# A change to a kernel

A Trainium2 kernel in Tile. Each change is traced through the code before it is run; then its result is given, and at the end why.

## The inputs

From the reference program:

~~~python
D_MODEL = 1024
BATCH = 1
SEQ = 1024
DEPTH = 1
CTX_LEN = 256
GRID_W = 64
D_MIX = 1024
HEAD_DIM = 64
N_Q_HEADS = 8
N_KV_HEADS = 2
Q_PER_KV = N_Q_HEADS // N_KV_HEADS
D_ATTN = N_Q_HEADS * HEAD_DIM
D_KV = N_KV_HEADS * HEAD_DIM
N_GM_GROUPS = 8
GM_GROUP_DIM = 64
D_GM = N_GM_GROUPS * GM_GROUP_DIM
CHUNK = 128
Q_BLOCK = 128
D_IN = D_ATTN + 2 * D_KV + 2 * D_GM
ROPE_THETA = 10000.0
N_EXPERTS = 16
CAPACITY_FACTOR = 2
EXPERT_FF = 2048
EPS = 1e-6
kernel_name = "hybrid_gqa_gmlp_ecmoe_dit_layer"
_drawn_inputs = setup_inputs
def setup_inputs(seed: int = 0) -> dict:
    key = jax.random.key(seed)
    ks = jax.random.split(key, 21)
    f32 = jnp.float32
    L = DEPTH
    def nrm(k, shape, s):
        return jax.random.normal(k, shape, f32) * s
    return {
        "x": nrm(ks[0], (BATCH, SEQ, D_MODEL), 1.0),
        "c": nrm(ks[1], (BATCH, D_MODEL), 1.0),
        "ctx": nrm(ks[2], (BATCH, CTX_LEN, D_MODEL), 1.0),
        "c_ctx": nrm(ks[3], (D_MODEL,), 1.0),
        "w_mod": nrm(ks[4], (L, D_MODEL, 6 * D_MODEL), D_MODEL ** -0.5),
        "b_mod": nrm(ks[5], (L, 6 * D_MODEL), 0.02),
        "g_mix": 1.0 + nrm(ks[6], (L, D_MODEL), 0.02),
        "g_ffn": 1.0 + nrm(ks[7], (L, D_MODEL), 0.02),
        "w_in": nrm(ks[8], (L, D_MODEL, D_IN), D_MODEL ** -0.5),
        "q_gain": 1.0 + nrm(ks[9], (L, HEAD_DIM), 0.02),
        "k_gain": 1.0 + nrm(ks[10], (L, HEAD_DIM), 0.02),
        "v_gain": 1.0 + nrm(ks[11], (L, D_GM), 0.02),
        "w_s": nrm(ks[12], (L, N_GM_GROUPS, CHUNK, CHUNK), CHUNK ** -0.5),
        "b_s": 1.0 + nrm(ks[13], (L, N_GM_GROUPS, CHUNK), 0.02),
        "w_out": nrm(ks[14], (L, D_MIX, D_MODEL), D_MIX ** -0.5),
        "w_router": nrm(ks[15], (L, D_MODEL, N_EXPERTS), D_MODEL ** -0.5),
        "w1": nrm(ks[16], (L, N_EXPERTS, D_MODEL, EXPERT_FF), D_MODEL ** -0.5),
        "w3": nrm(ks[17], (L, N_EXPERTS, D_MODEL, EXPERT_FF), D_MODEL ** -0.5),
        "w2": nrm(ks[18], (L, N_EXPERTS, EXPERT_FF, D_MODEL), EXPERT_FF ** -0.5),
        "g_final": 1.0 + nrm(ks[19], (D_MODEL,), 0.02),
    }
def setup_inputs(seed=0):
    import zlib
    import numpy as np
    out = dict(_drawn_inputs(seed))
    spreads = {}
    factors = {'ctx': 4.481,
     'g_mix': 2.947,
     'g_ffn': 2.778,
     'q_gain': 8.0,
     'k_gain': 8.0,
     'v_gain': 4.111,
     'b_s': 3.405,
     'g_final': 2.832}
    for name, (base, spread) in spreads.items():
        noise = np.random.default_rng([zlib.crc32(name.encode()), seed]).standard_normal(out[name].shape)
        drawn = base * np.exp(spread * noise) if base else spread * noise
        out[name] = __import__('jax').numpy.asarray(drawn.astype(out[name].dtype))
    for name, factor in factors.items():
        out[name] = (out[name] * factor).astype(out[name].dtype)
    return out
~~~

## The kernel

This version passes the check below. Parts that the changes do not touch are left out, as marked.

~~~python
from contextlib import ExitStack
from itertools import chain
import concourse.bass as bass
import concourse.tile as tile
from concourse import mybir
from concourse._compat import with_exitstack
F32 = mybir.dt.float32
F32R = mybir.dt.float32r
BF = mybir.dt.bfloat16
I32 = mybir.dt.int32
AF = mybir.ActivationFunctionType
OP = mybir.AluOpType
AX = mybir.AxisListType
PSUM = bass.MemoryType.PSUM
P = 128
D = 1024
S = 1024
CTX = 256
NT = S // P
NC = CTX // P
NK = NT + NC
DJ = D // P
HD = 64
NQ = 8
NKV = 2
QPK = NQ // NKV
NE = 16
CAP = 128
FF = 2048
EPS = 1e-6
BIG = 4096.0
def rows(ap, r0, nr, c0, nc_):
    w = ap.shape[-1]
    return bass.AP(tensor=ap.tensor, offset=ap.offset + r0 * w + c0,
                   ap=[[w, P], [P * w, nr // P], [1, nc_]])
def bcast(ap, n):
    return bass.AP(tensor=ap.tensor, offset=ap.offset, ap=[[0, P], [1, n]])
@with_exitstack
def layer(ctx: ExitStack, tc: tile.TileContext, a, out, dbg=None):
    nc = tc.nc
    dbg = dbg or {}
    def pool(name, bufs=1, side=None, **kw):
        return tc.alloc_tile_pool(name=name, bufs=bufs, side=side, reuse_waits="tile", **kw)
# ... lines 44 to 48 left out
    def w_pair():
        return [[whl.tile([P, 2, 512], F32R, name=n) for n in ("whi", "wlo")] for _ in range(2)]
    def w_part(pair, jj):
        return [w[:, jj % 2, :] for w in pair[jj // 2]]
    ident = consts.tile([P, P], F32, name="ident")
# ... lines 54 to 56 left out
    sel4 = consts.tile([4, 2], F32, name="sel4")
    nc.vector.tensor_add(sel4, ident[:4, 0:2], ident[:4, 2:4])
    mhalf = consts.tile([P, 20], F32, name="mhalf")
    nc.vector.memset(mhalf, -0.5)
    junk = consts.tile([P, 1], F32, name="junk")
    onec = consts.tile([P, 1], F32, name="onec")
    nc.vector.memset(onec, 1.0)
    def rsqrt_mean(dst, ss, n, w):
        nc.vector.tensor_scalar(dst, ss, 1.0 / n, EPS, op0=OP.mult, op1=OP.add)
        nc.gpsimd.tensor_tensor(dst, dst, mhalf[:, :w], op=OP.pow)
    NV = 32 + 48 + 8
    colv = consts.tile([P, NV], F32, name="colv")
    csil = consts.tile([P, DJ, 2], F32, name="csil")
    c4 = consts.tile([P, DJ, 4], F32R, name="c4")
    modc = consts.tile([P, 16, 2], F32, name="modc")
    modl = consts.tile([P, 32], F32, name="modl")
    B1, B2 = modc[:, 0:8, :], modl[:, 8:16]
    G1 = consts.tile([P, DJ, 2], F32, name="G1")
    G2 = consts.tile([P, DJ], F32, name="G2")
    wr = consts.tile([P, DJ, NE], F32, name="wr")
    brow = consts.tile([P, NE], F32, name="brow")
    affs = consts.tile([P, NT, NE], F32, name="affs")
    gate = consts.tile([P, NE], F32, name="gate")
    idx = consts.tile([P, NE], I32, name="idx")
    mixp = pool("mixp")
    HA = [mixp.tile([P, 2, DJ, P], F32R, name=f"H{i}") for i in range(2)]
    gms = pool("gms")
    def gm_tile(dt):
        return gms.tile([P, 4096], dt, name="gm")
    kvp = pool("kvp")
    K1 = kvp.tile([P, NKV, NK * P], F32R, name="K1")
    V = kvp.tile([P, NK * NKV, HD], F32, name="V")
    cosG, sinG = (kvp.tile([P, NT, 2, 32], F32, name=n) for n in ("cosG", "sinG"))
    QD = [kvp.tile([P, NQ, 2, HD], F32, name="qd")]
    pa = pool("pa", 1)
    HL = [kvp.tile([P, 4, DJ, P], F32R, name="HL0")]
    def h1_tiles(dt):
        return [kvp.tile([P, 4, DJ, P], dt, name=n) for n in ("HL1", "HH1")]
    def h_part(w, t):
        return (HA[t // 2][:, t % 2] if t < 4 else HH1[:, t - 4]) if w == 0 else HL[t // 4][:, t % 4]
# ... lines 97 to 100 left out
    vecs = xs.tile([NV, P], F32, name="vecs")
# ... lines 102 to 104 left out
    pv = psA.tile([P, 512], F32, name="tp", bufs=3)
# ... lines 106 to 109 left out
    def split_to(hi, lo, src, eng=None):
        nc.scalar.copy(hi, src)
        (eng or nc.vector).tensor_tensor(lo, src, hi.bitcast(F32), op=OP.subtract)
    XS = {}
    gm4 = gm_tile(F32)
    def x_load(kt):
        XS[kt] = gm4[:, (kt - 4) * D:(kt - 3) * D] if 4 <= kt < 8 else xs.tile(
            [P, D], F32, name="x", bufs=4)
        nc.sync.dma_start(XS[kt], a["x"][kt * P:(kt + 1) * P, :] if kt < NT else
                          a["ctx"][(kt - NT) * P:(kt - NT + 1) * P, :])
    def x_prep(kt):
        x = XS[kt]
        jk = xs.tile([P, D], BF, name="jk")
        r = xs.tile([P, 1], F32, name="r", bufs=3)
        nc.scalar.activation(jk, x, AF.Square, accum_out=r)
        rsqrt_mean(r, r, D, 1)
        yield
        nc.vector.tensor_scalar(x, x, r, None, op0=OP.mult)
        yield
    def x_steps(kts):
        gs = [x_prep(kt) for kt in kts]
        next(gs[0])
        for g, g2 in zip(gs, gs[1:] + [iter(())]):
            next(g2, None)
            yield
            next(g)
            yield
    def modulate(g, n, j):
        i = 1 if g == 2 else 0
        pt = psA.tile([P, 512], F32, name="tp", bufs=3)[:, :n * P]
        for t in range(n):
            nc.tensor.transpose(pt[:, t * P:(t + 1) * P], XS[g * 4 + t][:, j * P:(j + 1) * P], ident)
        h = xs.tile([P, 512], F32, name="h", bufs=2)[:, :n * P]
# ... lines 143 to 149 left out
    def kv_group(g, side, steps):
        n = 2 if g == 2 else 4
        ps = [psA.tile([P, 512], F32, name="pj", bufs=4) for _ in range(n)]
        modulate(g, n, 0)
        modulate(g, n, 1)
        for j in range(DJ):
            if j + 2 < DJ:
                modulate(g, n, j + 2)
            for t in range(n):
# ... lines 159 to 162 left out
                nc.tensor.matmul(ps[t][:, :256], hl, wkv[j // 4][0][:, j % 4, :], start=False, stop=(j == DJ - 1))
            for _ in range(steps):
                next(side, None)
        for t in range(n):
            kt = g * 4 + t
            nc.scalar.copy(kraw[:, kt], ps[t][:, :128].rearrange("p (g d) -> p g d", g=NKV))
            nc.scalar.copy(V[:, kt * NKV:(kt + 1) * NKV], ps[t][:, 128:256].rearrange("p (g d) -> p g d", g=NKV))
    pm1 = psA.tile([P, 512], F32, name="pk", bufs=1)[:, :32].rearrange("p (b i) -> p b i", i=2)
    wraw = [rawp.tile([P, 4, 512], F32, name="raw") for _ in range(2)]
# ... lines 172 to 174 left out
    wraw += [rawp.tile([P, 4, 512], F32, name="raw") for _ in range(2)]
    CB = (2, 3, 0, 1)
    def mod_load(n):
        nc.sync.dma_start(wraw[n], rows(a["w_mod"], n % 2 * 512, 512, CB[n // 2] * 512, 512))
    def mod_rows(n):
        jh = n % 2
        if jh == 0:
            XS["pr"] = psA.tile([P, 512], F32, name="pj", bufs=4)
# ... lines 183 to 191 left out
    def mod_columns(n, pr):
        mr = xs.tile([P, 512], F32, name="h", bufs=2)[:4]
        nc.vector.tensor_copy(mr, pr[:4, :])
        for b in range(4):
            nc.tensor.matmul(pm1[:, CB[n] * 4 + b, :], mr[:, b * P:(b + 1) * P], sel4, start=True, stop=True)
# ... lines 197 to 208 left out
    for n in range(8):
        mod_rows(n)
        if n == 2:
            pv = psA.tile([P, 512], F32, name="tp", bufs=3)
# ... lines 213 to 240 left out
    wraw = [rawp.tile([P, 4, 512], F32, name="raw") for _ in range(2)]
# ... lines 242 to 244 left out
    def w_steps():
        for jh in range(2):
            for jj in range(4):
                split_to(*w_part(wb[jh], jj), wraw[jh][:, jj, :], nc.gpsimd)
                yield
    wkv = [[w.rearrange("p a b -> p (a b)").rearrange("p (j c) -> p j c", j=4) for w in h] for h in wkv]
    cosT, sinT = (pa.tile([P, NT, 32], F32, name=n) for n in ("cosT", "sinT"))
    qgb = pa.tile([P, 2, 32], F32, name="qgb")
    kgb = pa.tile([P, HD], F32, name="kgb")
    vgb = pa.tile([P, 512], F32, name="vgb")
    wsT = pa.tile([P, 8, P], F32, name="wsT")
    kraw = pa.tile([P, NK, NKV, HD], F32, name="kraw")
# ... lines 257 to 264 left out
    HHC = gmc[:, 0]
# ... lines 266 to 273 left out
    wsr = pq_.tile([P, 8, P], F32, name="kr")
    nc.sync.dma_start(wsr, a["w_s"].rearrange("g i j -> i g j"))
    NS = 3 * NT
    C0 = (768 + 512, 768, 0)
    plan = {}
    def at(s, k, f, *args):
        plan.setdefault((s, k), []).append((f, args))
    wst = [wb, [None, None], [None, None]]
    wrest = rawp.tile([P, 4, 512], F32, name="raw")
    def w_load(n, jh, jj):
        r0 = jh * 512 + jj * P
        nc.sync.dma_start(wrest[:, jj, :], a["w_in"][r0:r0 + P, C0[n]:C0[n] + 512])
    def w_split(n, jh, jj):
        if jj == 0:
            wst[n][jh] = w_pair()
        split_to(*w_part(wst[n][jh], jj), wrest[:, jj, :], nc.vector if jh and jj % 2 == 0 else nc.gpsimd)
# ... lines 290 to 296 left out
    wg = rawp.tile([P, 4, 512], F32, name="raw")
    gs = {}
    def g_load(n):
        if n < 64:
            cb, j = divmod(n, DJ)
            nc.sync.dma_start(wg[:, n % 4, :], a["w_mod"][j * P:(j + 1) * P, 2048 + cb * 512:2560 + cb * 512])
    def g_unit(n):
        cb, j = divmod(n, DJ)
        if n < 64:
            if j == 0:
                gs[cb] = pq_.tile([P, 512], F32, name="g", bufs=2)
# ... lines 308 to 312 left out
        if j == 2 and cb:
            gs["pm"] = psA.tile([P, 512], F32, name="pk", bufs=1)
# ... lines 315 to 330 left out
    def k_norm(step):
        kv = kraw.rearrange("p t g d -> p (t g) d")
        if step == 0:
            ks["big"] = pq_.tile([P, NK, NKV, HD], F32, name="big")
            ks["ss"] = pq_.tile([P, NK * NKV], F32, name="kss")
            nc.scalar.activation(ks["big"], kraw, AF.Square)
        big, ss = ks["big"], ks["ss"]
        if step == 1:
            nc.vector.tensor_reduce(out=ss, in_=big.rearrange("p t g d -> p (t g) d"), axis=AX.X, op=OP.add)
            rsqrt_mean(ss, ss, HD, NK * NKV)
        if step == 2:
            nc.vector.tensor_tensor(kv, kv, ss.unsqueeze(2).to_broadcast([P, NK * NKV, HD]), op=OP.mult)
        if step == 3:
            nc.vector.tensor_tensor(kv, kv, kgb[:, None, :].to_broadcast([P, NK * NKV, HD]), op=OP.mult)
        if step == 4:
            ks["kr"] = pq_.tile([P, NT, NKV * 2, 32], F32, name="kr")
# ... lines 347 to 359 left out
    def k_pair(t2, step):
        if step == 0:
            kd = ks["kd"] = pq_.tile([P, 2, NKV, 2, HD], F32, name="vp")
# ... lines 363 to 366 left out
        if step == 1:
            pk = psA.tile([P, 512], F32, name="tp", bufs=3)
# ... lines 369 to 374 left out
        if step == 2:
            nc.scalar.copy(kc, ks["pk"])
        if step == 3:
            nc.vector.tensor_sub(kc[HD:], ks["pk"][HD:], kc[HD:].bitcast(F32))
# ... lines 379 to 383 left out
    def ws_transposed():
        for h in range(2):
            pw = psA.tile([P, 512], F32, name="tp", bufs=3)
            for g in range(4):
                nc.tensor.transpose(pw[:, g * P:(g + 1) * P], wsr[:, h * 4 + g, :], ident)
            nc.scalar.copy(wsT[:, h * 4:h * 4 + 4, :], pw.rearrange("p (g i) -> p g i", g=4))
    at(0, 7, ws_transposed)
    ps = {}
    vst = {}
    def v_norm(t):
        vg = vst[t] = pq_.tile([P, 512], F32, name="vv", bufs=2)
        nc.scalar.activation(vg, ps[t], AF.Gelu)
        sq = pq_.tile([P, 512], BF, name="jk")
        r = vst["r", t] = pq_.tile([P, 1], F32, name="r", bufs=2)
        nc.scalar.activation(sq, vg, AF.Square, accum_out=r)
        rsqrt_mean(r, r, 512, 1)
    def v_gain(t):
        if t % 2 == 0:
            vst["vp"] = pq_.tile([P, 8, 2, 64], F32, name="vp")
        nc.vector.scalar_tensor_tensor(vst["vp"][:, :, t % 2, :], vst[t].rearrange("p (g d) -> p g d", g=8),
                                       vst["r", t], vgb.rearrange("p (g d) -> p g d", g=8), op0=OP.mult, op1=OP.mult)
    def v_mix(t, hf):
        pm = vst["pm", hf] = psA.tile([P, 512], F32, name="tp", bufs=3).rearrange("p (g s d) -> p g s d", g=4, s=2)
        for gg in range(4):
            nc.tensor.matmul(pm[:, gg], wsT[:, hf * 4 + gg, :], vst["vp"][:, hf * 4 + gg], start=True, stop=True)
    def v_bias(t, hf):
        for s_ in range(2):
            nc.vector.tensor_tensor(
                gmall[t + s_].rearrange("p (g d) -> p g d", g=8)[:, hf * 4:hf * 4 + 4, :], vst["pm", hf][:, :, s_, :],
                bsc[:, hf * 4:hf * 4 + 4].unsqueeze(2).to_broadcast([P, 4, 64]), op=OP.add)
# ... lines 414 to 422 left out
    def u_gate(s):
        u = pq_.tile([P, 512], F32, name="vv", bufs=2)
        nc.scalar.activation(u, ps[s], AF.Gelu)
        nc.gpsimd.tensor_tensor(gmall[s - NT], gmall[s - NT], u, op=OP.mult)
# ... lines 427 to 429 left out
    def q_tables():
        g = qgb[:, None].to_broadcast([P, NT, 2, 32])
        nc.gpsimd.tensor_tensor(cosG, cosT.unsqueeze(2).to_broadcast([P, NT, 2, 32]), g, op=OP.mult)
        nc.gpsimd.tensor_tensor(sinG, sinT.unsqueeze(2).to_broadcast([P, NT, 2, 32]), g, op=OP.mult)
    at(14, 7, q_tables)
    qst = {}
    def q_norm(t):
        if t == 0:
            qst["tmp"] = pq_.tile([P, NK, NKV, HD], F32, name="big").rearrange("p t g d -> p (t g d)")
        sq = qst["tmp"][:, :512]
        nc.scalar.activation(sq, ps[2 * NT + t], AF.Square)
        ss = qst["ss", t] = kvp.tile([P, NQ], F32, name="ss", bufs=2)
        nc.vector.tensor_reduce(out=ss, in_=sq.rearrange("p (h d) -> p h d", h=NQ), axis=AX.X, op=OP.add)
        rsqrt_mean(ss, ss, HD, NQ)
    def q_gain(t):
        if t < NT - 1:
            qn = pq_.tile([P, NQ, HD], F32, name="vv", bufs=2)
        else:
            qn = pb_.tile([P, 512], F32, name="pf", bufs=4).rearrange("p (h d) -> p h d", h=NQ)
# ... lines 449 to 457 left out
    def q_rotate(t):
        qn = qst[t]
        xv = qn.rearrange("p h (s i) -> p h s i", s=2)
        if t % 4 == 0:
            w = mixp.tile([P, 2048], F32, name=f"H{t // 4}")
            qall.extend(w[:, i * 512:(i + 1) * 512] for i in range(4))
        dv = qall[t].rearrange("p (h s i) -> p h s i", h=NQ, s=2)
        ts = qst["tmp"][:, 512:1024] if t < NT - 1 else pb_.tile([P, 512], F32, name="pf", bufs=4)
# ... lines 466 to 478 left out
    def small_loads():
        nc.sync.dma_start(qgb.rearrange("p s i -> p (s i)"), bcast(a["q_gain"], HD))
        nc.sync.dma_start(wr, a["w_router"].rearrange("(j p) e -> p j e", p=P))
# ... lines 482 to 484 left out
    QAB = [[hflat[0][:, 2560:3072], hflat[0][:, 3072:3584]], [hflat[0][:, 3584:], hflat[1][:, 3584:]]]
    VH, VL = (hflat[i][:, :(1 + 2 * NK * NKV) * HD] for i in (1, 2))
    def k_second(g):
        nc.scalar.copy(K2[:HD, g], K1[:HD, g])
    def k_ones():
        nc.gpsimd.memset(K2[HD:].bitcast(F32), 1.0 / HD)
    def exp_table():
        nc.scalar.activation(junk, onec, AF.Exp)
    def v_ones():
        for w, val in ((VH, 1.0), (VL, 0.0)):
            w = w.rearrange("p (b d) -> p b d", d=HD)
            nc.gpsimd.memset(w[:, ::2, :].bitcast(F32), val)
    def v_split():
        hi, lo = (w.rearrange("p (b d) -> p b d", d=HD)[:, 1::2, :] for w in (VH, VL))
        split_to(hi, lo, V)
# ... lines 500 to 505 left out
    HORD = (0, 2, 1, 3)
    U = {}
    def head(u, psum, tags):
        ptile = lambda k: psum.tile([P, 512], F32, name=tags[k][0], bufs=tags[k][1])
# ... lines 510 to 520 left out
        QA, QB = QAB[0][u % 2], QAB[1][u % 2]
        nc.scalar.copy(QA, pq)
        nc.vector.tensor_sub(QB[:HD], pq[:HD], QA[:HD].bitcast(F32))
        yield
        mx = kvp.tile([P, QPK, 3], F32, name="mx", bufs=2)
# ... lines 526 to 542 left out
        m4 = kvp.tile([P, QPK], F32, name="m4", bufs=2)
# ... lines 544 to 546 left out
        for h in range(QPK):
            nc.tensor.transpose(pmx[:, h * P:(h + 1) * P], m4[:, h:h + 1].to_broadcast([P, P]), ident)
            yield
        nc.scalar.copy(QB[HD:], pmx[HD:])
        U[u] = (QA, QB)
    h0 = head(0, psA, (("tp", 3), ("tp", 3)))
    def head0(n):
        for _ in range(n):
            next(h0, None)
    for sk in ((18, 6), (19, 2), (19, 3), (19, 4), (19, 5), (20, 0)) + tuple(
            (s, k) for s in (20, 21, 22) for k in (2, 4, 6, 7)) + ((23, 0), (23, 3), (23, 4), (23, 5), (23, 6), (23, 6)):
        at(*sk, head0, 1)
    for s in range(NS):
        n, t = divmod(s, NT)
        p = ps[s] = psA.tile([P, 512], F32, name="pj", bufs=4)
        hh, hl = h_part(0, t), h_part(1, t)
        for j in range(DJ):
# ... lines 564 to 566 left out
            nc.tensor.matmul(p, hl[:, j, :], hi, start=False, stop=(j == DJ - 1))
            for f, args in plan.pop((s, j), ()):
                f(*args)
    for sk in sorted(plan):
        for f, args in plan[sk]:
            f(*args)
    for _ in h0:
        pass
# ... lines 575 to 579 left out
    psA.release()
    def dump(name, tl):
        if name in dbg:
            nc.gpsimd.dma_start(dbg[name], tl)
    psB = pool("psB", 1, space=PSUM)
    gtp = pool("gtp", side="right")
    gt1b = pb_.tile([P, D], F32, name="gt1b")
    gt2b = gtp.tile([P, D], F32, name="gt2b")
    def gates():
        nc.vector.scalar_tensor_tensor(G2, modl[:, 16:24], 1.0, gffnc, op0=OP.add, op1=OP.mult)
        pr = psB.tile([P, 512], F32, name="tp", bufs=2)
# ... lines 591 to 596 left out
        for c0, dst in ((0, gt1b), (24, gt2b)):
            for hf in range(2):
                pb = psB.tile([P, 512], F32, name="tp", bufs=2)
                for jj in range(4):
                    j = c0 + hf * 4 + jj
                    nc.tensor.transpose(pb[:, jj * P:(jj + 1) * P], modl[:, j:j + 1].to_broadcast([P, P]), ident)
                nc.scalar.copy(dst[:, hf * 512:(hf + 1) * 512], pb)
                yield
    def scores(u, kt):
        QA, QB = U[u]
        g = u % NKV
        pst = psB.tile([P, 512], F32, name="st", bufs=2)
        nc.tensor.matmul(pst, K1[:, g, kt * P:(kt + 1) * P], QA, start=True, stop=False)
        nc.tensor.matmul(pst, K2[:, g, kt * P:(kt + 1) * P], QB, start=False, stop=True)
        pf = pb_.tile([P, 512], F32, name="pf", bufs=4)
        nc.scalar.activation(pf, pst, AF.Exp, scale=HD ** -0.5)
        ph = pb_.tile([P, 512], F32R, name="ph", bufs=LAG + 1)
        if kt % 2 or kt == 4 or (u == 0 and kt == 0):
            nc.scalar.copy(ph, pf)
        else:
            nc.vector.tensor_copy(ph, pf)
        pl = pb_.tile([P, 512], F32R, name="pl", bufs=LAG + 1)
        (nc.vector if kt in PL_DVE else nc.gpsimd).tensor_tensor(pl, pf, ph.bitcast(F32), op=OP.subtract)
        return ph, pl
    def values(u, k, ph, pl):
        t, g = divmod(u, NKV)
        if k == 0:
            U["po", u] = psB.tile([P, 512], F32, name="po", bufs=2)
        po = U["po", u]
        b = (k * NKV + g) * 2 * HD
        for o, blk in enumerate((slice(b + HD, b + 3 * HD), slice(b, b + 2 * HD))):
            sl = slice(o * 256, (o + 1) * 256)
            for n, (st, mv) in enumerate(((VH, ph), (VL, ph), (VH, pl))):
                nc.tensor.matmul(po[:, sl], st[:, blk], mv[:, sl], start=(k == 0 and o == 0 and n == 0),
                                 stop=(k == NK - 1 and n == 2), skip_group_check=True)
        if k == NK - 1:
            del U["po", u], U[u]
            rec = pb_.tile([P, 256], F32, name="rec", bufs=1)
            nc.scalar.copy(rec[:HD], po[HD:, 0:256])
            nc.scalar.copy(rec[HD:], po[:HD, 256:512])
            U["rec"] = nc.vector.reciprocal(rec, rec)
            dst = qall[t][:, g * 256:(g + 1) * 256]
# ... lines 639 to 641 left out
    def w_out(cb, jh, later=None):
        raw = rawp.tile([P, 4, 512], F32, name="raw")
# ... lines 644 to 656 left out
    NU = NT * NKV
    LAG = 4
    PL_DVE = (2, 6)
# ... lines 660 to 690 left out
    w4 = [raw4.tile([P, 4, 512], F32R, name="raw") for _ in range(2)]
# ... lines 692 to 694 left out
    upper = pc_.tile([P, P], BF, name="upper")
# ... lines 696 to 698 left out
    ones_bf = pc_.tile([P, P], BF, name="ones_bf")
    nc.vector.memset(ones_bf, 1.0)
    slots = rt.tile([P, CAP], F32, name="slots")
    nc.gpsimd.iota(slots, pattern=[[1, CAP]], base=-int(BIG), channel_multiplier=0,
                   allow_small_or_imprecise_dtypes=True)
    info = rt.tile([P, NT, NE, 5], BF, name="info")
    pos = rt.tile([P, NT, NE], F32, name="pos")
    for t in range(NT):
        nc.vector.memset(info[:, t, :, 0:1], float(t))
    pio = pc_.tile([P, 1], F32, name="pio")
    nc.gpsimd.iota(pio, pattern=[[0, 1]], base=0, channel_multiplier=1, allow_small_or_imprecise_dtypes=True)
    nc.vector.tensor_copy(info[:, :, :, 1], pio[:, :, None].to_broadcast([P, NT, NE]))
    def cleaners(x, n):
        d = n // 2
        while d:
            y = pc_.tile([NE, CAP], F32, name="bit", bufs=4)
            xv, yv = (v.rearrange("e (b s d) -> e b s d", s=2, d=d) for v in (x, y))
            nc.vector.tensor_tensor(yv[:, :, 0, :], xv[:, :, 0, :], xv[:, :, 1, :], op=OP.max)
            nc.vector.tensor_tensor(yv[:, :, 1, :], xv[:, :, 0, :], xv[:, :, 1, :], op=OP.min)
            x = y
            d //= 2
            yield
        return x
    TOP = {}
    def sort_chunk(t, src):
        h = CAP // 2
        l = pc_.tile([NE, CAP], F32, name="l", bufs=2)
        for i in range(h // 8):
# ... lines 727 to 729 left out
            if i < h // 8 - 1:
                for k in range(2):
                    sk = src[:, k * h:(k + 1) * h]
                    nc.vector.match_replace(out=sk, in_to_replace=m8[k], in_values=sk, imm_value=-1.0)
            yield
        x = pc_.tile([NE, CAP], F32, name="bit", bufs=4)
# ... lines 736 to 739 left out
        if 0 < t < NT - 1:
            y = pc_.tile([NE, CAP], F32, name="bit", bufs=4)
# ... lines 742 to 744 left out
        if t < NT - 1:
            y = pc_.tile([NE, CAP], F32, name="top", bufs=2)
# ... lines 747 to 750 left out
    def c_load(t):
        xr = pc_.tile([P, D], F32, name="xr", bufs=3)
        nc.sync.dma_start(xr, a["x"][t * P:(t + 1) * P, :])
        mh = pc_.tile([P, DJ, P], F32R, name="mh", bufs=2)
        ml = pc_.tile([P, DJ, P], F32R, name="ml", bufs=2)
        split_to(mh[:, :4, :], ml[:, :4, :], qall[t].rearrange("p (j t) -> p j t", j=4), nc.gpsimd)
        pt = psC.tile([P, 512], F32, name="tp", bufs=2)
        for jj in range(4):
            nc.tensor.transpose(pt[:, jj * P:(jj + 1) * P], gmall[t][:, jj * P:(jj + 1) * P], ident)
        split_to(mh[:, 4:, :], ml[:, 4:, :], pt.rearrange("p (j t) -> p j t", j=4))
        return xr, mh, ml
    def c_proj(ps, mh, ml, cb, js):
        for j in js:
            hi, lo = w_part(wob[cb][j // 4], j % 4)
            nc.tensor.matmul(ps, mh[:, j, :], hi, start=(j == 0), stop=False)
            nc.tensor.matmul(ps, mh[:, j, :], lo, start=False, stop=False)
            nc.tensor.matmul(ps, ml[:, j, :], hi, start=False, stop=(j == DJ - 1))
    def c_half(t, cb, ps, xr, sq):
        sl = slice(cb * 512, (cb + 1) * 512)
        nc.vector.tensor_add(xr[:, sl], ps, xr[:, sl])
        jk = pc_.tile([P, 512], BF, name="jk", bufs=1)
# ... lines 772 to 777 left out
        nc.scalar.dma_start(acc[t * P:(t + 1) * P, :], xr)
        xn = pc_.tile([P, D], F32, name="xn", bufs=2)
        (nc.vector if t == NT - 1 else nc.gpsimd).tensor_scalar(xn, xr, sq[:, 2:3], None, op0=OP.mult)
        nc.scalar.dma_start(xn2d[t * P:(t + 1) * P, :], xn)
    def c_logits(hf, xr, pl):
        pt = psC.tile([P, 512], F32, name="tp", bufs=2)
        for jj in range(4):
            nc.tensor.transpose(pt[:, jj * P:(jj + 1) * P], xr[:, (hf * 4 + jj) * P:(hf * 4 + jj + 1) * P], ident)
        xT = pc_.tile([P, 4, P], F32, name="xT", bufs=2)
        (nc.vector if hf else nc.scalar).__getattribute__("tensor_copy" if hf else "copy")(
            xT, pt.rearrange("p (j t) -> p j t", j=4))
        for jj in range(4):
            j = hf * 4 + jj
            nc.tensor.matmul(pl[:, :NE], xT[:, jj, :], wr[:, j, :], start=(j == 0), stop=(j == DJ - 1))
    def c_soft(t, pl, r, dst):
        lg = pc_.tile([P, NE], F32, name="lg", bufs=2)
        st = pc_.tile([P, 4], F32, name="stt", bufs=2)
        nc.vector.scalar_tensor_tensor(lg, pl[:, :NE], r, brow, op0=OP.mult, op1=OP.add)
        nc.vector.tensor_reduce(out=st[:, 0:1], in_=lg, axis=AX.X, op=OP.max, negate=True)
        nc.scalar.activation(lg, lg, AF.Exp, bias=st[:, 0:1], accum_out=st[:, 1:2])
        TOP["st"] = st[:, 1:2]
        nc.vector.reciprocal(st[:, 2:3], st[:, 1:2])
        nc.vector.tensor_scalar(affs[:, t, :], lg, st[:, 2:3], None, op0=OP.mult)
        pT = psC.tile([P, 512], F32, name="pr", bufs=3)
        nc.tensor.transpose(pT[:NE, :P], affs[:, t, :], ident)
        nc.vector.tensor_copy(dst, pT[:NE, :P])
    ld, run = {0: c_load(0)}, iter(())
    back = None
    for t in range(NT + 1):
        if t < NT:
            xr, mh, ml = ld.pop(t)
            ps = psC.tile([P, 512], F32, name="pj", bufs=3)
            c_proj(ps, mh, ml, 0, range(DJ))
        if back is not None:
            tb, xb, pb, sqb = back
            c_logits(1, xb, pb)
            dst = pc_.tile([NE, CAP], F32, name="adst", bufs=2)
            c_soft(tb, pb, sqb[:, 2:3], dst)
            run = chain(run, sort_chunk(tb, dst))
        if t < NT:
            sq = pc_.tile([P, 4], F32, name="sq", bufs=3)
            c_half(t, 0, ps, xr, sq)
            ps = psC.tile([P, 512], F32, name="pj", bufs=3)
            c_proj(ps, mh, ml, 1, range(4))
            pl = psC.tile([P, 512], F32, name="pr", bufs=3)
            c_logits(0, xr, pl)
            c_proj(ps, mh, ml, 1, range(4, DJ))
            if t + 1 < NT:
                ld[t + 1] = c_load(t + 1)
            c_half(t, 1, ps, xr, sq)
            back = (t, xr, pl, sq)
        for _ in range(21):
            next(run, None)
    for _ in run:
        pass
    S3, F = TOP["x"], TOP["f"]
    def parts(dst3, src):
        t1 = pc_.tile([P, NT, NE], F32, name="pos2")
        nc.vector.tensor_copy(dst3[:, :, :, 2], src)
        nc.vector.tensor_sub(t1, src, dst3[:, :, :, 2])
        nc.vector.tensor_copy(dst3[:, :, :, 3], t1)
        nc.vector.tensor_sub(t1, t1, dst3[:, :, :, 3])
        nc.vector.tensor_copy(dst3[:, :, :, 4], t1)
    parts(info, affs)
    mm = pc_.tile([NE, CAP + 1], F32, name="mm")
    nc.vector.tensor_tensor(mm[:, :CAP - 1], S3[:, :CAP - 1], F[:, CAP - 2::-1], op=OP.min)
    nc.vector.tensor_copy(mm[:, CAP - 1:CAP], S3[:, CAP - 1:])
    nc.vector.tensor_copy(mm[:, CAP:], F[:, CAP - 1:])
    vstar = pc_.tile([NE, 1], F32, name="vstar")
    nc.vector.tensor_reduce(out=vstar, in_=mm, axis=AX.X, op=OP.max)
    pth = psC.tile([P, 512], F32, name="pr", bufs=3)
    nc.tensor.transpose(pth[:, 0:NE], vstar.to_broadcast([NE, P]), ident[:NE, :NE])
    ge = pc_.tile([P, NT, 2, NE], BF, name="ge")
    vb = pth[:, None, :NE].to_broadcast([P, NT, NE])
    nc.vector.tensor_tensor(ge[:, :, 0, :], affs, vb, op=OP.is_gt)
    nc.vector.tensor_tensor(ge[:, :, 1, :], affs, vb, op=OP.is_equal)
    pp_ = psC.tile([P, 512], F32, name="pr", bufs=3)
    pn = psC.tile([P, 512], F32, name="pr", bufs=3)
    ppv = pp_[:, :NT * 2 * NE].rearrange("p (t a e) -> p t (a e)", t=NT, a=2)
    gev = ge.rearrange("p t a e -> p t (a e)")
    nc.tensor.matmul(ppv, upper, gev, start=True, stop=False, skip_group_check=True)
    for c in range(NT - 1):
        nc.tensor.matmul(ppv[:, c + 1:, :], ones_bf, gev[:, c:c + 1, :].to_broadcast([P, NT - 1 - c, 2 * NE]),
                         start=False, stop=(c == NT - 2), skip_group_check=True)
    for c in range(NT):
        nc.tensor.matmul(pn[:, :NE], ones_bf, gev[:, c, :NE], start=(c == 0), stop=(c == NT - 1))
    above = pc_.tile([P, 1, NE], F32, name="above")
    nc.vector.tensor_copy(above[:, 0, :], pn[:, :NE])
    pos2 = pc_.tile([P, NT, NE], F32, name="pos2")
    nc.vector.scalar_tensor_tensor(pos, ppv[:, :, :NE], -BIG, ge[:, :, 0, :], op0=OP.add, op1=OP.mult)
    nc.vector.tensor_tensor(pos2, ppv[:, :, NE:], above.to_broadcast([P, NT, NE]), op=OP.add)
    nc.vector.scalar_tensor_tensor(pos2, pos2, -BIG, ge[:, :, 1, :], op0=OP.add, op1=OP.mult)
    nc.vector.tensor_add(pos, pos, pos2)
    dump("aff", affs)
    psC.release()
    pc_.release()
    gms.release()
    mixp.release()
    psD = pool("psD", 1, space=PSUM)
    raw3 = pool("raw3", 4)
    raw5 = pool("raw5", 3)
    pd = pool("pd", 1)
    mD = tc.manual_schedule()
    mD.__enter__()
    FIRST = (rawp, rawp, raw2, raw2, raw2, raw3, raw3, raw3, raw3, raw4, raw4)
    TURN = (rawp, rawp, raw2, raw5, raw5, raw5, raw2, raw2, raw3, raw3, raw3, raw3, raw4, raw4)
    NQT = NE * 4
    sel = rt.tile([P, NE, 5], F32, name="sel")
    BLK, HALF = [], []
    for i in range(NQT + 1):
        if i < NQT:
            e, q = divmod(i, 4)
            for w in ("w1", "w3"):
                for jh in range(2):
                    HALF += [(len(BLK), hf, i, w, jh * 2 + hf) for hf in range(2)]
                    BLK.append(rows(a[w][e], jh * 512, 512, q * 512, 512))
        if i:
            e, q = divmod(i - 1, 4)
            for fh in range(2):
                HALF += [(len(BLK), hf, i, "w2", fh * 2 + hf) for hf in range(2)]
                BLK.append(rows(a["w2"][e], q * 512 + fh * 256, 256, 0, D))
    NB = len(BLK)
    BLK += [rows(acc, k * 256, 256, 0, D) for k in range(NT // 2)]
    raws, pairs, after = {}, {}, {}
    place = lambda n: FIRST[n] if n < len(FIRST) else TURN[(n - len(FIRST)) % len(TURN)]
    users = {}
    for n in range(len(BLK)):
        us = users.setdefault(place(n).name, [])
        size = {rawp.name: 2, raw4.name: 2, raw3.name: 4}.get(place(n).name, 3)
        after[us[-size] if len(us) >= size else None, n] = 0
        us.append(n)
    after = {k: [n for p, n in after if p == k] for k, _ in after}
    def load(n, gate=None):
        if n < len(BLK):
            raws[n] = place(n).tile([P, 4, 512], F32, name="raw")
            src = BLK[n]
            if gate is not None:
                gate(raws[n][:, 0, 0:1], 0.0)
            nc.sync.dma_start(raws[n] if src.shape[1] == 4 else raws[n].rearrange("p a b -> p (a b)").rearrange(
                "p (j c) -> p j c", j=2), src)
    def split(m, eng=None):
        if m < len(HALF):
            n, hf = HALF[m][:2]
            pairs[m] = [whl.tile([P, 2, 512], F32R, name=nm) for nm in ("whi", "wlo")]
            if eng is None:
                split_to(*pairs[m], raws[n][:, hf * 2:hf * 2 + 2, :])
            else:
                for j in range(2):
                    split_to(*(w[:, j, :] for w in pairs[m]), raws[n][:, hf * 2 + j, :], eng)
            if hf:
                del raws[n]
                for k in after.get(n, ()):
                    load(k)
    for n in after[None]:
        if n < len(FIRST):
            load(n)
    nc.scalar.activation(junk, TOP["st"], AF.Silu)
    with tc.issue_after(TOP["pow"].ins):
        for m in range(6):
            split(m, nc.gpsimd)
    def choose(e):
        px = psD.tile([P, 512], F32, name="tp", bufs=2)
        oh = rt.tile([P, NT, CAP], BF, name="oh", bufs=1)
        nc.vector.tensor_tensor(oh, slots[:, None, :].to_broadcast([P, NT, CAP]),
                                pos[:, :, e:e + 1].to_broadcast([P, NT, CAP]), op=OP.is_equal)
        for c in range(NT):
            nc.tensor.matmul(px[:, :5], oh[:, c, :], info[:, c, e, :], start=(c == 0), stop=(c == NT - 1))
        nc.vector.tensor_copy(sel[:, e, :], px[:, :5])
        nc.vector.scalar_tensor_tensor(idx[:, e:e + 1], sel[:, e, 0:1], float(P), sel[:, e, 1:2], op0=OP.mult, op1=OP.add)
        nc.vector.tensor_add(gate[:, e:e + 1], sel[:, e, 2:3], sel[:, e, 3:4])
        nc.vector.tensor_add(gate[:, e:e + 1], gate[:, e:e + 1], sel[:, e, 4:5])
    XE, G = {}, {}
    def gather(e):
        G["xe"] = pd.tile([P, D], F32, name="xe", bufs=1)
        nc.gpsimd.indirect_dma_start(out=G["xe"], out_offset=None, in_=xn2d,
                                     in_offset=bass.IndirectOffsetOnAxis(ap=idx[:, e:e + 1], axis=0))
    def x_turn(e, hf):
        if hf == 0:
            XE[e] = [pd.tile([P, DJ, P], F32R, name=n, bufs=2) for n in ("xh", "xl")]
        G["pt", hf] = psD.tile([P, 512], F32, name="tp", bufs=2)
        for jj in range(4):
            nc.tensor.transpose(G["pt", hf][:, jj * P:(jj + 1) * P],
                                G["xe"][:, (hf * 4 + jj) * P:(hf * 4 + jj + 1) * P], ident)
    def x_scale(hf):
        xf = G["xf", hf] = pd.tile([P, 4, P], F32, name="xf", bufs=2)
        for jj in range(4):
            j, p = hf * 4 + jj, G["pt", hf][:, jj * P:(jj + 1) * P]
            if hf:
                nc.vector.tensor_scalar(xf[:, jj, :], p, G2[:, j:j + 1], B2[:, j:j + 1], op0=OP.mult, op1=OP.add)
            else:
                nc.scalar.activation(xf[:, jj, :], p, AF.Identity, scale=G2[:, j:j + 1], bias=B2[:, j:j + 1])
    def x_split(e, hf):
        hs = slice(hf * 4, hf * 4 + 4)
        split_to(XE[e][0][:, hs, :], XE[e][1][:, hs, :], G["xf", hf])
    def silu(i):
        s = G["s"] = pd.tile([P, 512], F32, name="s", bufs=1)
        nc.scalar.activation(s, PS[i][0], AF.Silu)
    def hidden(i):
        nc.vector.tensor_mul(G["s"], G["s"], PS[i][1])
    def h_turn(i):
        G["ph"] = psD.tile([P, 512], F32, name="tp", bufs=2)
        for k in range(4):
            nc.tensor.transpose(G["ph"][:, k * P:(k + 1) * P], G["s"][:, k * P:(k + 1) * P], ident)
    def h_high():
        G["th"], G["tl"] = (pd.tile([P, 4, P], F32R, name=n, bufs=1) for n in ("th", "tl"))
        nc.scalar.copy(G["th"], G["ph"].rearrange("p (j t) -> p j t", j=4))
    def h_low():
        nc.vector.tensor_sub(G["tl"], G["ph"].rearrange("p (j t) -> p j t", j=4), G["th"].bitcast(F32))
    def y_scale(e, cb):
        if cb == 0:
            G["ye"] = pd.tile([P, D], F32, name="ye", bufs=1)
        sl = slice(cb * 512, (cb + 1) * 512)
        nc.vector.scalar_tensor_tensor(G["ye"][:, sl], PY[e][cb], gate[:, e:e + 1], gt2b[:, sl], op0=OP.mult, op1=OP.mult)
    def y_add(e):
        nc.gpsimd.indirect_dma_start(out=acc, out_offset=bass.IndirectOffsetOnAxis(ap=idx[:, e:e + 1], axis=0),
                                     in_=G["ye"], in_offset=None, compute_op=OP.add)
    def last_rows():
        G["gf"] = pd.tile([P, D], F32, name="xe", bufs=1)
        nc.gpsimd.dma_start(G["gf"], bcast(a["g_final"], D))
        io = pd.tile([P, D], F32, name="xl", bufs=2)
        nc.gpsimd.iota(io, pattern=[[1, D]], base=0, channel_multiplier=0, allow_small_or_imprecise_dtypes=True)
        row = pd.tile([P, 1], F32, name="row", bufs=1)
        s15 = sel[:, NE - 1, :]
        nc.vector.scalar_tensor_tensor(row, s15[:, 0:1], float(P), s15[:, 1:2], op0=OP.mult, op1=OP.add)
        G["oh"] = pd.tile([P, NT, P], F32R, name="xh", bufs=2)
        nc.vector.tensor_scalar(G["oh"].rearrange("p t c -> p (t c)"), io, row, None, op0=OP.is_equal)
    plan = {}
    PS, PY = {}, {}
    at(NQT - 3, 4, last_rows)
    for i in range(NQT):
        at(i, 5, silu, i)
        at(i, 9, hidden, i)
        at(i, 11, h_turn, i)
        at(*((i + 1, 0) if i < NQT - 1 else (i, 11)), h_high)
        at(*((i + 1, 2) if i < NQT - 1 else (i, 11)), h_low)
    for e in range(NE):
        if e < NE - 1:
            at(4 * e + 5, 0, y_scale, e, 0)
            at(4 * e + 5, 1, y_scale, e, 1)
            at(4 * e + 5, 1, y_add, e)
        if e:
            at(e - 1, 5, choose, e)
            at(4 * e - 3 if e == 1 else 4 * e - 4, 0, gather, e)
            for hf in range(2):
                at(4 * e - 1, 0 + hf, x_turn, e, hf)
                at(4 * e - 1, 2 + hf, x_scale, hf)
                at(4 * e - 1, 4 + hf, x_split, e, hf)
    choose(0)
    gather(0)
    for n in after[None]:
        if n >= len(FIRST):
            load(n, nc.gpsimd.memset)
    for f in (lambda hf: x_turn(0, hf)), x_scale, (lambda hf: x_split(0, hf)):
        for hf in range(2):
            f(hf)
    LA = 4
    k, now = 0, 0
    for h, (n, hf, i, w, part) in enumerate(HALF):
        if i != now:
            for k in range(k, 12):
                for f, args in plan.pop((now, k), ()):
                    f(*args)
            k, now = 0, i
        if h + LA >= 6:
            split(h + LA)
        pr = pairs.pop(h)
        if w == "w2":
            e, q = divmod(i - 1, 4)
            if q == 0 and part == 0:
                PY[e] = [psD.tile([P, 512], F32, name=f"py{c}", bufs=1) for c in range(2)]
            hi, lo = (x.rearrange("p a b -> p (a b)") for x in pr)
            th, tl = G["th"][:, part, :], G["tl"][:, part, :]
            fst, lst = q == 0 and part == 0, q == 3 and part == 3
            for cb in range(2):
                sl = slice(cb * 512, (cb + 1) * 512)
                nc.tensor.matmul(PY[e][cb], th, hi[:, sl], start=fst, stop=False)
                nc.tensor.matmul(PY[e][cb], th, lo[:, sl], start=False, stop=False)
                nc.tensor.matmul(PY[e][cb], tl, hi[:, sl], start=False, stop=lst)
        else:
            if w == "w1" and part == 0:
                PS[i] = [psD.tile([P, 512], F32, name=f"p{c}", bufs=2) for c in (1, 3)]
            p = PS[i][w == "w3"]
            xh, xl = XE[i // 4]
            for jj in range(2):
                j = part * 2 + jj
                hi, lo = (x[:, jj, :] for x in pr)
                nc.tensor.matmul(p, xh[:, j, :], hi, start=(j == 0), stop=False)
                nc.tensor.matmul(p, xh[:, j, :], lo, start=False, stop=False)
                nc.tensor.matmul(p, xl[:, j, :], hi, start=False, stop=(j == DJ - 1))
        for f, args in plan.pop((i, k), ()):
            f(*args)
        k += 1
    yp = [whl.tile([P, 2, 512], F32R, name=nm) for nm in ("whi", "wlo")]
    for cb in range(2):
        y_scale(NE - 1, cb)
        split_to(*(w[:, cb, :] for w in yp), G["ye"][:, cb * 512:(cb + 1) * 512])
    zs, rs = {}, {}
    def z_add(t):
        z = zs[t] = raws[NB + t // 2].rearrange("p a b -> p (a b)")[:, t % 2 * D:(t % 2 + 1) * D]
        for cb in range(2):
            pz = psD.tile([P, 512], F32, name=("p1", "p3")[cb], bufs=2)
            for w in range(2):
                nc.tensor.matmul(pz, G["oh"][:, t, :], yp[w][:, cb, :], start=(w == 0), stop=(w == 1))
            zc = z[:, cb * 512:(cb + 1) * 512]
            nc.vector.tensor_tensor(zc, pz, zc, op=OP.add)
        jk = pd.tile([P, D], BF, name="s", bufs=1)
        rs[t] = pd.tile([P, 1], F32, name="r", bufs=3)
        nc.scalar.activation(jk, z, AF.Square, accum_out=rs[t])
    def z_norm(t):
        z, r = zs[t], rs[t]
        if t % 2 and t < NT - 1:
            nc.scalar.activation(z, z, AF.Copy, scale=r)
            nc.gpsimd.tensor_tensor(z, z, G["gf"], op=OP.mult)
        else:
            nc.vector.scalar_tensor_tensor(z, z, r, G["gf"], op0=OP.mult, op1=OP.mult)
        nc.sync.dma_start(out[t * P:(t + 1) * P, :], z)
    for t in range(NT + 1):
        if t < NT:
            z_add(t)
            rsqrt_mean(rs[t], rs[t], D, 1)
        if t:
            z_norm(t - 1)
    mD.__exit__(None, None, None)
    pd.release()
    for p in (raw5, raw3, psD, rt, raw4, raw2, gtp, whl, rawp, consts):
        p.release()
_INS = {"x": (S, D), "c": (D,), "ctx": (CTX, D), "c_ctx": (D,), "w_mod": (D, 6 * D), "b_mod": (6 * D,),
        "g_mix": (D,), "g_ffn": (D,), "w_in": (D, 1792), "q_gain": (HD,), "k_gain": (HD,), "v_gain": (512,),
        "w_s": (8, P, P), "b_s": (8 * P,), "w_out": (D, D), "w_router": (D, NE), "w1": (NE, D, FF),
        "w3": (NE, D, FF), "w2": (NE, FF, D), "g_final": (D,)}
def _tables(np):
    inv = np.float32(10000.0) ** (-np.arange(16, dtype=np.float32) / np.float32(16))
    n = np.arange(S)
    ang = np.concatenate([(n // 64).astype(np.float32)[:, None] * inv,
                          (n % 64).astype(np.float32)[:, None] * inv], axis=1).astype(np.float32)
    lay = lambda t: np.ascontiguousarray(t.astype(np.float32).reshape(NT, P, 32).transpose(1, 0, 2))
    return {"cos_t": lay(np.cos(ang)), "sin_t": lay(np.sin(ang))}
def kernel(**inputs):
    import numpy as _np
    import concourse.bacc as _bacc
    from concourse.bass_utils import run_bass_kernel_spmd as _run
    nc = _bacc.Bacc("TRN2", target_bir_lowering=False, num_devices=1)
    host = {n: _np.ascontiguousarray(inputs[n]).reshape(s) for n, s in _INS.items()}
    host.update(_tables(_np))
    arrays, aps = {}, {}
    for name, v in host.items():
        arrays[f"in_{name}_dram"] = v
        aps[name] = nc.dram_tensor(f"in_{name}_dram", v.shape, mybir.dt.from_np(v.dtype), kind="ExternalInput").ap()
    out = nc.dram_tensor("out_0_dram", (S, D), F32, kind="ExternalOutput").ap()
    with tile.TileContext(nc) as tc:
        layer(tc, aps, out)
    r = _run(nc, [arrays], core_ids=[0])
    return r.results[0]["out_0_dram"].reshape(1, S, D)
~~~

## The check

Each version is built for the chip and then run in the instruction-level simulator with its race detector on. The run must end, and the outputs must be finite and agree with the reference within bounds. A version can fail by a data race, a semaphore race, a deadlock, NaN or inf, wrong values, a read of memory that it has not written, or a refusal by the build. The simulator fills memory that was never written with NaN and refuses most reads of bytes that still belong to an earlier tile. Tile gives a tile its slot at its first write; tiles of one tag take their slots in the order in which the code first writes them, while other ready work may be reordered; a deadlock over slots is found when the kernel is built.

## Change 1, to the kernel above

~~~diff
--- before.py
+++ after.py
@@ -1006,10 +1006,9 @@
     at(NQT - 3, 4, last_rows)
     for i in range(NQT):
         at(i, 5, silu, i)
-        at(i, 9, hidden, i)
-        at(i, 11, h_turn, i)
-        at(*((i + 1, 0) if i < NQT - 1 else (i, 11)), h_high)
-        at(*((i + 1, 2) if i < NQT - 1 else (i, 11)), h_low)
+        steps = ((i, 9), (i, 11), (i + 1, 0), (i + 1, 2)) if i < NQT - 1 else ((i, 7), (i, 9), (i, 9), (i, 11))
+        for sk, f, args in zip(steps, (hidden, h_turn, h_high, h_low), ((i,), (i,), (), ())):
+            at(*sk, f, *args)
     for e in range(NE):
         if e < NE - 1:
             at(4 * e + 5, 0, y_scale, e, 0)
@@ -1091,12 +1090,13 @@
         else:
             nc.vector.scalar_tensor_tensor(z, z, r, G["gf"], op0=OP.mult, op1=OP.mult)
         nc.sync.dma_start(out[t * P:(t + 1) * P, :], z)
-    for t in range(NT + 1):
+    for t in range(NT + 2):
         if t < NT:
             z_add(t)
-            rsqrt_mean(rs[t], rs[t], D, 1)
-        if t:
-            z_norm(t - 1)
+        if 0 < t <= NT:
+            rsqrt_mean(rs[t - 1], rs[t - 1], D, 1)
+        if t > 1:
+            z_norm(t - 2)
     mD.__exit__(None, None, None)
     pd.release()
     for p in (raw5, raw3, psD, rt, raw4, raw2, gtp, whl, rawp, consts):
~~~

### Trace

1. The diff, in order.
 - Hunk 1a: for `i < NQT - 1`, `hidden`, `h_turn`, `h_high`, `h_low` stay at `(i, 9)`, `(i, 11)`, `(i + 1, 0)`, `(i + 1, 2)`. Touches the `plan` keys only.
 - Hunk 1b: for i = 63 the four move from (63,9), (63,11), (63,11), (63,11) to (63,7), (63,9), (63,9), (63,11). Touches SBUF tags "s", "th", "tl", PSUM tags "tp", "p3", and the dictionary entries `G["th"]`, `G["tl"]`, `G["ph"]`.
 - Hunk 2: the final loop runs t = 0..9. `rsqrt_mean` lags `z_add` by one trip and `z_norm` by two. Touches tag "r" (bufs=3), the `raws[NB..]` tiles and `out`.

2. Key arithmetic for i < 63. i = 0 gives (0,9), (0,11), (1,0), (1,2). i = 62 gives (62,9), (62,11), (63,0), (63,2). These equal the old keys. Within one key the registration order across `at` calls also stays: silu, hidden, h_turn, h_high, h_low per i. Nothing changes here.

3. What runs at each k of trip 63? `HALF` is built per i as w1 (jh 0,1 by hf 0,1), w3 likewise, then w2 of i - 1. So k = 0..3 is w1, k = 4..7 is w3, and k = 8..11 is w2 with `divmod(62, 4)` = (15, 2), parts 0..3. Planned functions are popped at `plan.pop((i, k), ())`, after the matmuls of that k. Trip 64 has only w2 with (15, 3), k = 0..3.

4. Does `hidden(63)` at (63,7) read an unfinished `PS[63][1]`? The w3 group ends with `stop=(j == DJ - 1)`, at part 3, jj 1, j = 7, which is k = 7. The function is emitted after those matmuls, and `silu(63)` was emitted at (63,5), after w1 ended at k = 3. Tile orders the Vector read behind the PE write, and `G["s"]` is written by silu first. Complete operands, so this move is sound.

5. `h_turn(63)` at (63,9) transposes `G["s"]` into a fresh "tp" bank. Tag "tp" has bufs=2; the previous user, `h_turn(62)`, was read by `h_high` at (63,0) and `h_low` at (63,2). For e = 16 there is no x_turn, so no other "tp" tile is between. The slot is available.

6. `h_high` at (63,9): does anything still need the old `G["th"]` and `G["tl"]`? The line is `G["th"], G["tl"] = (pd.tile([P, 4, P], F32R, name=n, bufs=1) for n in ("th", "tl"))`, so both dictionary entries are replaced by new tiles in Python at that point. The w2 branch reads them per half: `th, tl = G["th"][:, part, :], G["tl"][:, part, :]`. By hand:
 - k = 8, part 0: the entries hold the tiles of i = 62, written at (63,0) and (63,2). Right.
 - k = 9, part 1: same tiles. Right. Then h_turn and h_high run and the entries become the tiles of i = 63.
 - k = 10, part 2, still w2 of i = 62: `th` is the new tile, carrying hidden values of quarter 3 instead of quarter 2. `tl` is the new "tl" tile.
 - k = 11, part 3: the same.
 - After k = 11's matmuls, (63,11) runs `h_low`, the first and only write of the new "tl".

7. Is the new "tl" tile written before the k = 10 read by another line? The only writer is `nc.vector.tensor_sub(G["tl"], ...)` in `h_low`, whose entries are (63,2), which wrote the tile of i = 62, and (63,11). The tile is created at (63,9) by `h_high`, whose only instruction writes `th`. The matmuls `nc.tensor.matmul(PY[e][cb], tl, hi[:, sl], start=False, stop=lst)` at k = 10 and k = 11, two each, therefore take a stationary operand from a tile never written at that point in the program. Dependencies follow the traced order, so `h_low` becomes a later writer behind these reads, not a producer for them. The read has no producer on any schedule, as `mD` follows the order of the code.

8. How does this show? The tag has bufs=1. The single "tl" slot holds the bytes of i = 62's tile, and the new tile gets its slot only at its first write. A read ahead of that is a read of a tile without contents of its own: either the bytes belong to the earlier tile, which is refused, or they are unwritten. It is not simply a finite wrong value, although the `th` mix-up alone would give one: for expert 15, rows 256..511 of quarter 2 of w2 would be multiplied by quarter 3's hidden values, and quarter 2's own would be lost. The unwritten read comes in the same k = 10 half, before any output is compared.

9. Could it be a slot deadlock instead? The new "th" waits for the release of the old "th", whose last readers are the k = 9 matmuls, already emitted. The new "tl" write in `h_low` likewise waits only for the old "tl" readers up to k = 9, plus the k = 10 and 11 reads of its own tile. No wait in the printed lines points backwards, except if the builder makes a reader wait for an allocation; that handling is not printed.

10. Trip 64 afterwards: `th` and `tl` of i = 63 are both written by then, so its parts 0..3 are right. The harm is confined to k = 10 and 11 of trip 63.

11. Final loop, slots of "r" (bufs=3). Trip t allocates r[t] and, after that, normalises with r[t-2]. At t = 3, r[3] takes r[0]'s slot, whose last reader `z_norm(0)` was emitted at t = 2. Three live at most: r[1], r[2], r[3]. Fits.

12. Final loop ends and values. t = 0: z_add(0). t = 1: z_add(1), rsqrt(0). t = 2: z_add(2), rsqrt(1), z_norm(0). t = 8: rsqrt(7), z_norm(6). t = 9: z_norm(7). Each rsqrt precedes its norm, and all eight rows go out once. The z views lie in four separate accumulator blocks `raws[NB + t // 2]` that stay allocated, so the delay overwrites none. "s" as `jk` is scratch with no later reader. No fault here.

13. Weighing. The final loop closes, and the move of `hidden` closes by the stop at k = 7. The `h_high` move is certain on every schedule: it rebinds both entries two w2 halves early. Wrong values from `th` would come at the end; the read of the never-written "tl" at k = 10 is met first. The forecast is a read of memory that its tile has not written, with a build-time refusal or stall of that read as the lesser alternatives.

Verdict before the run: it reads memory that it has not written, or goes out of bounds (chance of passing: 2 in 100).

### Result

The version read memory that it had not written, or went out of bounds.

~~~text
RuntimeError: Attempt to read data for sbuf tensor tl_17277 (id: 3243) accessed memory that's potentially conflicting with
  - tl_17175 (line 982, id: 3222)
~~~

## Trying a fix

Steps 6 to 8 found it: `tl_17277` is the "tl" tile that `h_high` creates at (63,9), and `tl_17175` (line 982) is the earlier tile whose bytes still fill the one slot. `h_high` must run after the k = 11 matmuls, before `h_low`.

~~~diff
--- before.py
+++ after.py
@@ -1007,5 +1007,5 @@
     for i in range(NQT):
         at(i, 5, silu, i)
-        steps = ((i, 9), (i, 11), (i + 1, 0), (i + 1, 2)) if i < NQT - 1 else ((i, 7), (i, 9), (i, 9), (i, 11))
+        steps = ((i, 9), (i, 11), (i + 1, 0), (i + 1, 2)) if i < NQT - 1 else ((i, 7), (i, 9), (i, 11), (i, 11))
         for sk, f, args in zip(steps, (hidden, h_turn, h_high, h_low), ((i,), (i,), (), ())):
             at(*sk, f, *args)
~~~

All four w2 halves of trip 63 now read the tiles of i = 62. At (63,11) `h_high` and then `h_low` write the new pair before trip 64 reads it. `hidden` and `h_turn` stay two halves earlier, behind the complete w3 group. No tile or buffer is added, and "tp" still has its two slots. The remaining risk is the delayed final loop, which the first fault hid: its three "r" tiles fit bufs=3 and each `rsqrt_mean` precedes its `z_norm`. Chance of passing: 94 in 100.

The patched version passed the check.

The pass confirms that the patched version reads only written "th" and "tl" tiles in the simulator; it was not run on a chip. The patch cures the fault. It gives up the advance of `h_high` alone. "`h_high` must run after the k = 11 matmuls" holds only for the shared entries: entries kept per quarter, with a second buffer for tag "th", could let it run earlier. The lagged final loop passed only together with the rest.

## Why change 1 failed

The deciding rule is in the code: a lookup in `G` returns the newest binding, and creating a tile writes nothing into it. Before the change `h_high` and `h_low` both ran at (63,11), behind the last lookup for quarter 62.

A chip would be harmed as well (not run): by the code, parts 2 and 3 multiply quarter 62's w2 rows by quarter 63's `th`, whatever the `tl` bytes hold.

The trace in hindsight. Steps 6 and 7 decided it, and they hold. The recount agrees: twelve halves in trip 63 with w2 at k = 8 to 11, four in trip 64, rows 256..511 of the quarter affected, three live "r" tiles.

Step 7's "on any schedule" leans on `manual_schedule`, whose behaviour is not printed, but the missing producer follows from the traced order alone. The message settles step 8's either-or: the bytes belonged to an earlier tile. It also answers step 9, since what was reported was a read and not a deadlock. The `th` mix-up of step 8 is a second fault on the same two halves, and the patched version removes it with the same move. That version retains the lagged final loop, in line with steps 11 and 12.

To carry over. When a planned step that rebinds a shared dictionary entry is moved earlier, list each later lookup of that entry and check which tile it returns, and whether every tile bound there has its writer emitted before that lookup.
